# A change to a kernel

A Trainium2 kernel in raw Bass. Each change is traced through the code before it is run; then its result is given, and at the end why.

## The inputs

From the reference program:

~~~python
D_MODEL = 1024
BATCH = 1
SEQ = 512
DEPTH = 1
DEC_BATCH = 8
DEC_SEQ = 16
PAST_LEN = 256
CHUNK = 64
D_MIX = D_MODEL
D_CONV = D_MIX // 2
CONV_W = 3
N_HEADS = 8
HEAD_DIM = (D_MIX - D_CONV) // N_HEADS
N_KV_HEADS = 2
GROUP = N_HEADS // N_KV_HEADS
ROT_DIM = HEAD_DIM // 4
ROPE_THETA = 500000.0
N_IDX_HEADS = 8
IDX_DIM = 64
IDX_ROT_DIM = IDX_DIM // 4
TOP_K = 256
Q_BLOCK = 128
D_FF = 2816
EPS = 1e-6
SPLITS = (D_CONV, D_CONV, D_CONV,
          N_HEADS * HEAD_DIM, N_KV_HEADS * HEAD_DIM, N_KV_HEADS * HEAD_DIM,
          N_IDX_HEADS * IDX_DIM, IDX_DIM, N_IDX_HEADS)
D_IN = sum(SPLITS)
SPLIT_POINTS = tuple(int(s) for s in np.cumsum(SPLITS)[:-1])
kernel_name = 'hybrid_conv_dsa_macaron_stream_step'
_drawn_inputs = setup_inputs
def setup_inputs(seed: int = 0) -> dict:
    key = jax.random.key(seed)
    ks = jax.random.split(key, 24)
    f32 = jnp.float32
    nrm = lambda k, shape, s: jax.random.normal(k, shape, f32) * s
    gain = lambda k, n: 1.0 + nrm(k, (DEPTH, n), 0.02)
    return {
        'x_prompt': nrm(ks[0], (BATCH, SEQ, D_MODEL), 1.0),
        'x_sample': nrm(ks[1], (DEC_BATCH, DEC_SEQ, D_MODEL), 1.0),
        'cache_k': nrm(ks[2], (DEPTH, DEC_BATCH, PAST_LEN, N_KV_HEADS, HEAD_DIM), 1.0),
        'cache_v': nrm(ks[3], (DEPTH, DEC_BATCH, PAST_LEN, N_KV_HEADS, HEAD_DIM), 1.0),
        'cache_idx_k': nrm(ks[4], (DEPTH, DEC_BATCH, PAST_LEN, IDX_DIM), 1.0),
        'state_conv': nrm(ks[5], (DEPTH, DEC_BATCH, CONV_W - 1, D_CONV), 0.5),
        'ffn1_norm': gain(ks[6], D_MODEL),
        'ffn1_w_gate': nrm(ks[7], (DEPTH, D_MODEL, D_FF), D_MODEL ** -0.5),
        'ffn1_w_up': nrm(ks[8], (DEPTH, D_MODEL, D_FF), D_MODEL ** -0.5),
        'ffn1_w_down': nrm(ks[9], (DEPTH, D_FF, D_MODEL), D_FF ** -0.5),
        'mix_norm': gain(ks[10], D_MODEL),
        'w_in': nrm(ks[11], (DEPTH, D_MODEL, D_IN), D_MODEL ** -0.5),
        'conv_w': nrm(ks[12], (DEPTH, CONV_W, D_CONV), CONV_W ** -0.5),
        'q_norm': gain(ks[13], HEAD_DIM),
        'k_norm': gain(ks[14], HEAD_DIM),
        'idx_k_norm': gain(ks[15], IDX_DIM),
        'w_out': nrm(ks[16], (DEPTH, D_MIX, D_MODEL), D_MIX ** -0.5),
        'ffn2_norm': gain(ks[17], D_MODEL),
        'ffn2_w_gate': nrm(ks[18], (DEPTH, D_MODEL, D_FF), D_MODEL ** -0.5),
        'ffn2_w_up': nrm(ks[19], (DEPTH, D_MODEL, D_FF), D_MODEL ** -0.5),
        'ffn2_w_down': nrm(ks[20], (DEPTH, D_FF, D_MODEL), D_FF ** -0.5),
    }
def setup_inputs(seed=0):
    import zlib
    import numpy as np
    out = dict(_drawn_inputs(seed))
    spreads = {}
    factors = {'ffn1_norm': 3.549,
     'q_norm': 25.371,
     'k_norm': 8.607,
     'idx_k_norm': 3.037,
     'ffn2_norm': 8.0}
    for name, (base, spread) in spreads.items():
        noise = np.random.default_rng([zlib.crc32(name.encode()), seed]).standard_normal(out[name].shape)
        drawn = base * np.exp(spread * noise) if base else spread * noise
        out[name] = __import__('jax').numpy.asarray(drawn.astype(out[name].dtype))
    for name, factor in factors.items():
        out[name] = (out[name] * factor).astype(out[name].dtype)
    return out
~~~

## The kernel

This version passes the check below. Parts that the changes do not touch are left out, as marked.

~~~python
from contextlib import ExitStack
import numpy as np
import concourse.bass as bass
from concourse import mybir
F32 = mybir.dt.float32
F32R = mybir.dt.float32r
BF16 = mybir.dt.bfloat16
ALU = mybir.AluOpType
ACT = mybir.ActivationFunctionType
AX = mybir.AxisListType
P = 128
D = 1024
C = D // P
F = 2816
NF = F // P
SEQ, NB, NT, PAST = 512, 8, 16, 256
TOK = SEQ + NB * NT
TT = TOK // P
HALF = TOK // 2
HD = 64
# ... lines 21 to 26 left out
SD = PAST + P
TAKEN = -3.4e38
NEVER = -3.0e38
OFF = -1.0e30
# ... lines 31 to 36 stand in the diff
NJ = TT * len(TOK_N)
TOK_BANKS = (0, 1, 2, 3, 4, 5, 0, 1, 2, 3, 7, 0, 1, 2, 3)
X_PARTS = ((0, 1), (1, 2), (2, 4), (4, 6), (6, 8))
# ... lines 40 to 55 stand in the diff
        rbc = sb("rbc", [P, TOK])
        sqacc = sb("sqacc", [P, TOK])
# ... lines 58 to 75 left out
        ident_bf = bft[:, 8, :]
        gain = lambda s, c: sm[:, 8 * s + c:8 * s + c + 1]
# ... lines 78 to 91 stand in the diff
        qit_k = sb("qit_k", [P, 4 * TOK])
        q_all = sb("q_all", [P, NG * TOK])
        kt = sb("kt", [P, TOK])
        kit = sb("kit", [P, TOK])
        ikc_v = sb("ikc_v", [P, 2048])
# ... lines 97 to 104 stand in the diff
        stat = sb("stat", [P, 3 * 40])
        head_ss = sb("head_ss", [P, 55])
# ... lines 107 to 113 left out
        qt = q_all[:, 0:4 * SEQ].rearrange("p (j t) -> p j t", j=4)
        qt_s = q_all[:, 4 * SEQ:].rearrange("p (b j t) -> p j b t", b=NB, j=4)
# ... lines 116 to 122 stand in the diff
        rot = [(sqacc if n < 2 else sq)[:, 320 * (n % 2):320 * (n % 2) + 320] for n in range(4)]
        score_at = {1: 0, 2: 256, 3: 640, 4: 1152}
# ... lines 125 to 132 left out
        raw_in = [sem("raw_in0"), sem("raw_in1")]
# ... lines 134 to 137 left out
        quarter_hi = sem("quarter_hi")
        hi_ready = sem("hi_ready")
# ... lines 140 to 145 stand in the diff
        sq_added = sem("sq_added")
        colsum_done = sem("colsum_done")
# ... lines 148 to 152 left out
        glu_g_ready = sem("glu_g_ready")
        glu_free = sem("glu_free")
        tanh_ready = sem("tanh_ready")
        glu_m_ready = sem("glu_m_ready")
        hid_ready = sem("hid_ready")
        hh_ready = sem("hh_ready")
        hl_ready = sem("hl_ready")
        res_added = sem("res_added")
# ... lines 161 to 163 left out
        proj_evac = sem("proj_evac")
# ... lines 165 to 262 left out
        def wait_unit_used(eng, U):
            if U < U_TOK:
                eng.wait_ge(unit_done, U + 1)
# ... lines 266 to 269 left out
            else:
                eng.wait_ge(proj_job, NPROJ + 4 * (U - U_OUT) + 4)
# ... lines 272 to 279 left out
        def attended(buf, t):
# ... lines 281 to 286 stand in the diff
        @block.sync
        def _(sp):
            def load(U, slot, src, n, wait=True):
# ... lines 290 to 298 stand in the diff
                            load_x(sp, i + 1)
                    load(1, 1, gu[1], 2048, wait=False)
# ... lines 301 to 314 stand in the diff
                load(U, U % 2, wconv[n], 2048)
            for n, U in enumerate(range(U_OUT, U_FFN2)):
                load(U, U % 2, wout[n], 2048)
            sp.wait_ge(k_ready, 1)
            sp.wait_ge(ki_ready, 1)
            sp.wait_ge(conv_done, 4)
            sp.wait_ge(tok_evac, NJ)
            sp.dma_start(k_out, zkv[:, :, 0:128]).then_inc(kv_stored, 16)
# ... lines 323 to 329 stand in the diff
            sp.wait_ge(kv_stored, 64)
            sp.wait_ge(y_stored, 16 * C)
        @block.tensor
        def _(pe):
# ... lines 334 to 347 left out
            def column_sums(stage):
                pe.wait_ge(sq_added, (C - 1) * (stage + 1))
                for t in range(TT):
                    mm = pe.matmul(ps[:, 7, t:t + 1], sqacc[:, t * P:(t + 1) * P], ones[:, 0:1],
                                   start=True, stop=True)
                mm.then_inc(colsum_done, 1)
# ... lines 354 to 360 left out
            def glu_part(slot, m, c):
                b = 4 * slot + 2 * m
                return token_halves((b, b + 1), weight(wh, slot, 8 * m + c), weight(wl, slot, 8 * m + c),
                                    xh[:, c, :], xl[:, c, :], c == 0, c == C - 1)
            def glu_unit(slot):
                for m in range(2):
# ... lines 367 to 372 stand in the diff
                    order = [(f, j) for j in range(4) for f in range(2)]
                for f, j in order:
                    if first and f == 0:
                        pe.wait_ge(*bank_waits[j])
                    mm = token_halves((2 * j, 2 * j + 1), weight(wh, slot, 4 * f + j),
# ... lines 378 to 381 left out
                    if last and f == 1 and j < 3:
                        mm.then_inc(down_done, 1)
                mm.then_inc(unit_done, 1)
            def ffn(k):
                stage, base = 2 * k, U_FFN2 * k
                if k:
                    pe.wait_ge(lo_ready, base + 1)
                for part, (cs, m) in enumerate((cs, m) for cs in (range(0, 4), range(4, 8)) for m in range(2)):
                    if k == 0:
                        pe.wait_ge(*((part_lo, part + 1) if part < 3 else (lo_ready, 1)))
                    if k and cs[0] == 0:
                        pe.wait_ge(proj_evac, NPROJ + 2 * NOUT - 1 + m)
                    for c in cs:
# ... lines 395 to 397 left out
                        mm = glu_part(0, m, c)
                    if k and part == 2:
                        column_sums(stage)
                mm.then_inc(unit_done, 1)
                pe.wait_ge(lo_ready, base + 2)
# ... lines 403 to 408 left out
                pe.wait_ge(rbc_ready, stage + 1)
# ... lines 410 to 425 stand in the diff
                down(9, slot=1)
                down(10, last=True, slot=0)
                down(11, first=True, slot=1, bank_waits=[(res_added, C * k + j + 1) for j in range(4)])
# ... lines 429 to 436 left out
            def tok_part(g, half, t, i):
                U, J = U_TOK + 2 * g + half, TT * g + t
                c = 4 * half + i
                mm = three(ps[:, TOK_BANKS[J], 0:TOK_N[g]], xh[:, c, t * P:(t + 1) * P],
# ... lines 441 to 454 left out
            def turn_token_tile(job, pieces):
                wait_bank_free(pe, job)
                for i, piece in enumerate(pieces):
                    mm = pe.transpose(ps[:, bank(job), i * P:(i + 1) * P], piece, ident)
# ... lines 459 to 486 left out
            def proj_part(b, c):
                U = U_CONV + b // 2 if b < NPROJ else U_OUT + (b - NPROJ) // 4
# ... lines 489 to 665 left out
        def _(act):
            def copy(out, in_, scale=1.0):
                return nc.scalar.activation(out, in_, ACT.Copy, scale=scale)
            def split_hi(U, k, slot, n):
                act.wait_ge(raw_in[slot], 16 * (k + slot))
                copy(wh[:, slot, 0:n], raw[:, slot, 0:n]).then_inc(hi_ready, 1)
            def operand_hi(stage, c):
                copy(xh[:, c, :], x[:, c, :], scale=gain(stage, c)).then_inc(xh_ready, 1)
            def square(stage, c):
                if stage and c == 0:
                    act.wait_ge(bcast_done, stage)
                if c > 2:
                    act.wait_ge(sq_added, (C - 1) * stage + c - 2)
                dst = sqacc if c == 0 else (sq, sq_odd)[c % 2]
                nc.scalar.activation(dst[:, :], x[:, c, :], ACT.Square).then_inc(sq_ready, 1)
# ... lines 681 to 691 left out
            def ffn(k):
                base = U_FFN2 * k
                if k == 0:
                    act.wait_ge(small_in, 16)
                for c in range(C):
                    if k == 0:
                        act.wait_ge(x_in[x_part(c)], 16)
                    else:
                        act.wait_ge(proj_evac, NPROJ + NOUT + c + 1)
                        if c >= 4:
                            act.wait_ge(proj_job, NPROJ + 2 * NOUT)
# ... lines 703 to 707 left out
                    if k == 0 and c in (0, 1, 4, 5):
                        i = (0, 1, None, None, 2, 3)[c]
                        act.wait_ge(part_in[i], 16)
                        copy(first_part(wh, i), first_part(raw, i)).then_inc(part_hi if i < 3 else hi_ready, 1)
                if k:
                    mixer_hi(base + 1)
                else:
                    for c in range(2, 4):
                        square(0, c)
                    split_hi(1, 0, 1, 2048)
# ... lines 718 to 759 stand in the diff
            def tok_out(g, t):
                act.wait_ge(tok_job, TT * (2 * g + 1) + t + 1)
                s, p = rstd[:, t:t + 1], ps[:, TOK_BANKS[TT * g + t], :]
# ... lines 763 to 765 left out
                for a, b, dst in pieces:
                    ins = copy(dst, p[:, a:b], scale=s)
                ins.then_inc(tok_evac, 1)
            def turned_out(job, dst, n):
                wait_bank_full(act, job)
                src = ps[:, bank(job), 0:n * P]
                if len(dst.shape) == 3:
                    src = src.rearrange("p (j t) -> p j t", j=n)
                elif len(dst.shape) == 4:
                    src = src.rearrange("p (j b t) -> p j b t", j=n, b=NB)
                copy(dst, src).then_inc(bank_free[bank(job)], 1)
# ... lines 777 to 885 left out
        def _(dve):
# ... lines 887 to 891 left out
            def split_lo(n_ready, slot, n):
                dve.wait_ge(hi_ready, n_ready)
                dve.tensor_tensor(wl[:, slot, 0:n], raw[:, slot, 0:n], wh[:, slot, 0:n].bitcast(F32),
                                  ALU.subtract).then_inc(lo_ready, 1)
# ... lines 896 to 902 left out
            def operand_lo(stage, c):
                dve.wait_ge(xh_ready, C * stage + c + 1)
                dve.scalar_tensor_tensor(out=xl[:, c, :], in0=x[:, c, :], scalar=gain(stage, c),
                                         in1=xh[:, c, :].bitcast(F32), op0=ALU.mult, op1=ALU.subtract)\
                    .then_inc(xl_ready, 1)
# ... lines 908 to 919 left out
            def both(b):
                return ps[:, b:b + 2, 0:HALF]
            def halves(ap):
                return ap.rearrange("p (a b) -> p a b", a=2)
            def add_residual(c, b, scale):
                dve.scalar_tensor_tensor(out=halves(x[:, c, :]), in0=both(b), scalar=scale,
                                         in1=halves(x[:, c, :]), op0=ALU.mult, op1=ALU.add)\
                    .then_inc(res_added, 1)
            def ffn(k):
                base = U_FFN2 * k
                if k == 0:
                    for c in range(C):
                        operand_lo(0, c)
                        if c in (0, 1, 4, 5):
                            i = (0, 1, None, None, 2, 3)[c]
                            dve.wait_ge(*((part_hi, i + 1) if i < 3 else (hi_ready, 1)))
                            dve.tensor_tensor(first_part(wl, i), first_part(raw, i),
                                              first_part(wh, i).bitcast(F32), ALU.subtract)\
                                .then_inc(part_lo if i < 3 else lo_ready, 1)
                    split_lo(2, 1, 2048)
                else:
                    for c in range(4, C):
                        operand_lo(2, c)
                    mixer_lo(base + 1)
# ... lines 944 to 1002 stand in the diff
                if k == 0:
                    mixer_lo(U_TOK + 1)
            def rotate(z, n, ready):
# ... lines 1006 to 1014 left out
                ins = dve.tensor_tensor(x2, c, d, ALU.add)
                if ready is None:
                    link(ins)
                else:
                    ins.then_inc(ready, 1)
# ... lines 1020 to 1033 left out
            def add_head(t, h):
# ... lines 1035 to 1038 left out
                if h == 0:
                    ins = dve.tensor_scalar(s, r, w, None, ALU.mult)
# ... lines 1041 to 1305 left out
def tables():
# ... lines 1307 to 1313 left out
    return np.concatenate([np.eye(P, dtype=np.float32), cos, sin, same_t, spread, same_b, other], axis=1)
def bf_tables():
# ... lines 1316 to 1318 left out
    return np.concatenate([expand, np.eye(P, dtype=bool)[:, None, :]], axis=1).astype(mybir.dt.np(BF16))
def lay_out(i):
    a = {k: np.asarray(v) for k, v in i.items()}
# ... lines 1322 to 1330 stand in the diff
    tok = np.concatenate([w_in[:, 2816:2888], w_in[:, 2304:2816], w_in[:, 2048:2304], q], axis=1)
    starts = np.cumsum((0,) + TOK_N)
# ... lines 1333 to 1358 left out
OUTS = {"y_out": (P, C, TOK), "k_out": (P, TT, P), "v_out": (P, TT, P), "ik_out": (P, TT, HD),
        "conv_out": (P, 4, NB + 1, 2)}
def build(nc, arrays):
# ... lines 1362 to 1367 stand in the diff
    import concourse.bacc as bacc
# ... lines 1369 to 1381 left out
~~~

## The check

Each version is built for the chip and then run in the instruction-level simulator with its race detector on. The run must end, and the outputs must be finite and agree with the reference within bounds. A version can fail by a data race, a semaphore race, a deadlock, NaN or inf, wrong values, a read of memory that it has not written, or a refusal by the build. The simulator fills memory that was never written with NaN and refuses most reads of bytes that still belong to an earlier tile.

## Change 1, to the kernel above

~~~diff
--- before.py
+++ after.py
@@ -31,6 +31,12 @@
 MASKED = 1.0e30
 BIG = 3.0e38
 GU, DN = NF, NF
+PLAIN = 4
+PAIRS = (NF - PLAIN) // 2
+SETS = 2 * PAIRS
+TAIL = 16
+DOWN_ORDER = tuple(range(11)) + (0, 1, 4, 5, 2, 3, 6, 7, 8, 9, 10)
+Q4 = 4 * P
 UF = GU + DN
 U_TOK, U_CONV, U_OUT, U_FFN2 = UF, UF + 6, UF + 12, UF + 16
 TOK_N = (420, 420, 512)
@@ -40,16 +46,20 @@
 WARM_UP = 16
 NPROJ, NOUT = 12, 8
 def trunk(nc, xt, gu1, dn1, gu2, dn2, wtok, wconv, wout, small, gains, kcache, vcache, ikcache,
-          conv_past, tables, bf_tables, y_out, k_out, v_out, ik_out, conv_out):
+          conv_past, tables, bf_tables, x_keep, y_out, k_out, v_out, ik_out, conv_out):
     with ExitStack() as ctx:
         def sb(name, shape, dt=F32):
             return ctx.enter_context(nc.sbuf_tensor(name, shape, dt))
         def sem(name):
             return ctx.enter_context(nc.semaphore(name))
         ps = ctx.enter_context(nc.psum_tensor("ps", [P, 8, 512], F32))
+        with ExitStack() as operands_scope:
+            xr = operands_scope.enter_context(nc.sbuf_tensor("xr", [P, C, TOK], F32R))
         x = sb("x", [P, C, TOK])
-        xh = sb("xh", [P, C, TOK], F32R)
-        xl = sb("xl", [P, C, TOK], F32R)
+        with ExitStack() as operands_scope:
+            xh = operands_scope.enter_context(nc.sbuf_tensor("xh", [P, C, TOK], F32R))
+            xl = operands_scope.enter_context(nc.sbuf_tensor("xl", [P, C, TOK], F32R))
+        hid = sb("hid", [P, NF * TOK])
         raw = sb("raw", [P, 2, 2048])
         wh = sb("wh", [P, 2, 2048], F32R)
         wl = sb("wl", [P, 2, 2048], F32R)
@@ -78,14 +88,22 @@
         conv_w = lambda i, j: sm[:, 24 + 3 * i + j:25 + 3 * i + j]
         with ExitStack() as ffn_scope:
             fs = lambda name, shape, dt=F32: ffn_scope.enter_context(nc.sbuf_tensor(name, shape, dt))
-            hid = fs("hid", [P, NF * TOK])
-            glu_g = fs("glu_g", [P, TOK])
-            glu_t = fs("glu_t", [P, TOK])
+            with ExitStack() as sums_scope:
+                xd = sums_scope.enter_context(nc.sbuf_tensor("xd", [P, 5, 2, 2 * TOK], F32))
+            xs = fs("xs", [P, 5, 2, 2 * TOK], F32R)
+            sums = fs("sums", [P, 2 * Q4])
+            quart = fs("quart", [P, 4, HALF])
+            snap = fs("snap", [P, 3, HALF])
             glu_u = fs("glu_u", [P, TOK])
-            hh = fs("hh", [P, 2, 2 * TOK], F32R)
-            hl = fs("hl", [P, 2, 2 * TOK], F32R)
         sq_odd = glu_u
-        zq = sb("zq", [P, TT, 512])
+        glu_t = sqacc
+        hh, hl = xs[:, 0:2, 0, :], xs[:, 0:2, 1, :]
+        wh_flat = wh[:, :, :].rearrange("p s n -> p (s n)")
+        wl_flat = wl[:, :, :].rearrange("p s n -> p (s n)")
+        spare = hid[:, TAIL * TOK:]
+        zq = spare[:, 0:TT * 512].rearrange("p (t n) -> p t n", t=TT)
+        conv_g = spare[:, 4 * TOK:5 * TOK]
+        conv_v = spare[:, 5 * TOK:6 * TOK]
         zkv = sb("zkv", [P, TT, 256])
         zki = sb("zki", [P, TT, P])
         zwi = sb("zwi", [P, TT, 8])
@@ -97,8 +115,6 @@
         score = sb("score", [P, 256 + 384 + 512 + SD + PAD])
         mask = sb("mask", [P, 128 + 256 + 384 + 512 + SD], BF16)
         rp = sb("rp", [P, 2, 512])
-        conv_g = sb("conv_g", [P, TOK])
-        conv_v = sb("conv_v", [P, TOK])
         conv_b = sb("conv_b", [P, TOK])
         conv_u = sb("conv_u", [P, 2 + SEQ + NB * (NT + 2)])
         conv_o = sb("conv_o", [P, 4, TOK])
@@ -116,7 +132,7 @@
         kct = qit_k[:, 0:2048].rearrange("p (b s) -> p b s", b=NB)
         ikct = ikc_v[:, :].rearrange("p (b s) -> p b s", b=NB)
         vc = ikc_v[:, :].rearrange("p (b k d) -> p b k d", b=NB, k=2)
-        zq_flat = zq[:, :, :].rearrange("p t n -> p (t n)")
+        zq_flat = spare[:, 0:TT * 512]
         wt = zq_flat[:, 0:1024].rearrange("p (s n) -> p s n", s=2)
         late_rp = zq_flat[:, 1024:2048].rearrange("p (s n) -> p s n", s=2)
         att = zq_flat[:, 2048:2560]
@@ -140,6 +156,21 @@
         lo_ready = sem("lo_ready")
         unit_done = sem("unit_done")
         down_done = sem("down_done")
+        prod_done = sem("prod_done")
+        snap_ready = sem("snap_ready")
+        sum_ready = sem("sum_ready")
+        set_hi = sem("set_hi")
+        set_lo = sem("set_lo")
+        out_ready = sem("out_ready")
+        quart_tanh = sem("quart_tanh")
+        gated = sem("gated")
+        pair_hid = sem("pair_hid")
+        xn_ready = sem("xn_ready")
+        xt_ready = sem("xt_ready")
+        xo_hi = sem("xo_hi")
+        xo_lo = sem("xo_lo")
+        x_kept = sem("x_kept")
+        x_back = [sem("x_back0"), sem("x_back1")]
         xh_ready = sem("xh_ready")
         xl_ready = sem("xl_ready")
         sq_ready = sem("sq_ready")
@@ -281,6 +312,28 @@
             if t == 4:
                 return buf[:, 4:8, SEQ:TOK].rearrange("p g (b t) -> p b g t", b=NB)
             return buf[:, 4:8, t * P:(t + 1) * P]
+        def operand(i, part):
+            if i < 5:
+                return xs[:, i, part, :].rearrange("p (c t) -> p c t", c=4)
+            side = part if i == 5 else 1 - part
+            return xr[:, 4 * (i - 5):4 * (i - 4), HALF * side:HALF * (side + 1)]
+        def quadrant(i, j):
+            return x[:, 4 * i:4 * (i + 1), HALF * j:HALF * (j + 1)]
+        X_SOURCE = (quadrant(0, 0), quadrant(1, 0),
+                    *(xd[:, i, 1, :].rearrange("p (c t) -> p c t", c=4) for i in range(2, 5)),
+                    quadrant(1, 1), quadrant(1, 0))
+        RING = (0, 1, 2, 3, 4, 6, 5)
+        W_PARTS = ((0, 2), (2, 4), (6, 7), (4, 6))
+        def ring(buf, part):
+            a, b = W_PARTS[part]
+            return buf[:, Q4 * a:Q4 * b]
+        def set_source(slot, part):
+            if part == 1:
+                return sums[:, :]
+            a, b = ((0, 2), None, (1, 2), (2, 4))[part]
+            return raw[:, slot, Q4 * a:Q4 * b]
+        def pair_block(p):
+            return (TAIL + PLAIN + 2 * p) % NF
         def unit_n(U):
             return 4 * TOK_N[(U - U_TOK) // 2] if U < U_CONV else 2048
         block = ctx.enter_context(nc.Block())
@@ -290,9 +343,9 @@
                 if wait:
                     sp.wait_ge(lo_ready, U - 1)
                 sp.dma_start(raw[:, slot, 0:n], src).then_inc(raw_in[slot], 16)
-            def ffn(gu, dn, base):
-                first = 0
-                if base == 0:
+            def ffn(k, gu, dn, kept):
+                base = U_FFN2 * k
+                if k == 0:
                     for i in range(4):
                         sp.dma_start(first_part(raw, i), gu[0][:, part_cols(i)]).then_inc(part_in[i], 16)
                         if i:
@@ -301,14 +354,26 @@
                     for dst, src in ((tab[:, :], tables), (gn[:, :, :], gains), (bft[:, :, :], bf_tables),
                                      (cpast[:, :, :, :], conv_past)):
                         sp.dma_start(dst, src).then_inc(consts_in, 16)
-                    first = 1
-                with sp.Fori(first, GU // 2) as i:
+                else:
+                    for s in range(2):
+                        load(base + s, s, gu[s], 2048)
+                    for c in range(C):
+                        sp.wait_ge(proj_evac, NPROJ + NOUT + c + 1)
+                        sp.dma_start(kept[:, c, :], x[:, c, :]).then_inc(x_kept, 16)
+                with sp.Fori(1, GU // 2) as i:
                     for s in range(2):
                         load(base + 2 * i + s, s, gu[2 * i + s], 2048)
-                with sp.Fori(0, DN // 2) as i:
+                for v in range(4):
+                    load(base + GU + v, v % 2, dn[v], 1024)
+                sp.wait_ge(unit_done, UF * k + GU)
+                for v in range(4, 12):
+                    load(base + GU + v, v % 2, dn[v], 1024)
+                    c = v - 4
+                    sp.dma_start(x[:, c, :], kept[:, c, :]).then_inc(x_back[c // 4], 16)
+                with sp.Fori(6, DN // 2) as i:
                     for s in range(2):
                         load(base + GU + 2 * i + s, s, dn[2 * i + s], 1024)
-            ffn(gu1, dn1, 0)
+            ffn(0, gu1, dn1, xt)
             for n, U in enumerate(range(U_TOK, U_CONV)):
                 load(U, U % 2, wtok[n, :, 0:unit_n(U)], unit_n(U))
             for n, U in enumerate(range(U_CONV, U_OUT)):
@@ -323,7 +388,7 @@
             sp.dma_start(v_out, zkv[:, :, 128:256]).then_inc(kv_stored, 16)
             sp.dma_start(ik_out, zki[:, :, 0:HD]).then_inc(kv_stored, 16)
             sp.dma_start(conv_out, cstate[:, :, :, :]).then_inc(kv_stored, 16)
-            ffn(gu2, dn2, U_FFN2)
+            ffn(1, gu2, dn2, x_keep)
             for c in range(C):
                 sp.wait_ge(res_added, C + c + 1)
                 sp.dma_start(y_out[:, c, :], x[:, c, :]).then_inc(y_stored, 16)
@@ -367,6 +432,54 @@
                     for c in range(C):
                         mm = glu_part(slot, m, c)
                 mm.then_inc(unit_done, 1)
+            def partial(out, ah, al, bh, bl, first, last):
+                pe.matmul(out, ah, bh, start=first, stop=False, skip_group_check=True)
+                pe.matmul(out, ah, bl, start=False, stop=False, skip_group_check=True)
+                return pe.matmul(out, al, bh, start=False, stop=last, skip_group_check=True)
+            def product(slot, i, fresh, acc, last=True):
+                out, ah, al = ps[:, 4 * slot + acc, 0:HALF], wh_flat, wl_flat
+                bh, bl, at = operand(i, 0), operand(i, 1), Q4 * RING[i]
+                for c in range(4):
+                    w = slice(at + P * c, at + P * (c + 1))
+                    mm = partial(out, ah[:, w], al[:, w], bh[:, c, :], bl[:, c, :], fresh and c == 0, last and c == 3)
+                return mm
+            def set_unit(k, p, slot, first=False):
+                g = SETS * k + 2 * p + slot
+                U = U_FFN2 * k + PLAIN + 2 * p + slot
+                pe.wait_ge(set_lo, 3 * g + 1)
+                if first:
+                    pe.wait_ge(glu_free, PLAIN * k + 3 + slot)
+                    pe.wait_ge(xo_lo, 7 * k + 1)
+                elif slot == 0:
+                    pe.wait_ge(gated, 4 * (PAIRS * k + p))
+                else:
+                    pe.wait_ge(pair_hid, 4 * (PAIRS * k + p))
+                product(slot, 0, True, 0, last=False).then_inc(prod_done, 1)
+                if first:
+                    pe.wait_ge(xo_lo, 7 * k + 2)
+                product(slot, 1, True, 1).then_inc(prod_done, 1)
+                pe.wait_ge(set_lo, 3 * g + 2)
+                pe.wait_ge(snap_ready, 3 * g + 1)
+                if first:
+                    pe.wait_ge(xo_lo, 7 * k + 3)
+                product(slot, 2, False, 0, last=False).then_inc(prod_done, 1)
+                if first:
+                    pe.wait_ge(xo_lo, 7 * k + 4)
+                product(slot, 3, True, 2, last=False).then_inc(prod_done, 1)
+                pe.wait_ge(lo_ready, U + 1)
+                pe.wait_ge(snap_ready, 3 * g + 2)
+                if first:
+                    pe.wait_ge(xo_lo, 7 * k + 5)
+                product(slot, 4, False, 0, last=False).then_inc(prod_done, 1)
+                pe.wait_ge(set_lo, 3 * g + 3)
+                pe.wait_ge(snap_ready, 3 * g + 3)
+                if first:
+                    pe.wait_ge(xo_lo, 7 * k + 6)
+                product(slot, 5, False, 2).then_inc(prod_done, 1)
+                pe.wait_ge(out_ready, 3 * g + 2)
+                if first:
+                    pe.wait_ge(xo_lo, 7 * k + 7)
+                product(slot, 6, False, 0).then_inc(unit_done, 1)
             def down_unit(slot, first, last, bank_waits=None):
                 order = [(f, j) for f in range(2) for j in range(4)]
                 if last:
@@ -410,16 +523,21 @@
                 for c in range(C):
                     mm = glu_part(1, 1, c)
                 mm.then_inc(unit_done, 1)
-                with pe.Fori(1, GU // 2) as i:
+                for s in range(2):
+                    pe.wait_ge(lo_ready, base + s + 3)
+                    pe.wait_ge(glu_free, PLAIN * k + s + 1)
+                    glu_unit(s)
+                for s in range(2):
+                    set_unit(k, 0, s, first=True)
+                with pe.Fori(1, PAIRS) as i:
                     for s in range(2):
-                        pe.wait_ge(lo_ready, base + 2 * i + s + 1)
-                        pe.wait_ge(glu_free, GU * k + 2 * i + s - 1)
-                        glu_unit(s)
+                        set_unit(k, i, s)
                 def down(v, first=False, last=False, slot=0, bank_waits=None):
                     pe.wait_ge(lo_ready, base + GU + v + 1)
                     pe.wait_ge(hl_ready, DN * k + v + 1)
                     down_unit(slot, first, last, bank_waits)
-                down(0, first=True, slot=0, bank_waits=[(glu_free, GU * (k + 1) - (j < 2)) for j in range(4)])
+                down(0, first=True, slot=0, bank_waits=[(gated, 4 * PAIRS * (k + 1)) if j < 2 else (pair_hid, 4 * PAIRS * (k + 1))
+                                                   for j in range(4)])
                 with pe.Fori(0, 4) as i:
                     down(2 * i + 1, slot=1)
                     down(2 * i + 2, slot=0)
@@ -718,42 +836,123 @@
                     for c in range(4, C):
                         square(0, c)
                 rstd_out(2 * k)
-                def glu_step(u, half, s, n):
-                    act.wait_ge(unit_done, UF * k + u + 1)
-                    split_hi(None, base // 2 + half + 1, s, n)
-                    act.wait_ge(glu_g_ready, GU * k + u + 1)
-                    nc.scalar.activation(glu_t[:, :], glu_g[:, :], ACT.Tanh, scale=0.5).then_inc(tanh_ready, 1)
-                def hidden_hi(pair, tile_pair, s):
+                first = UF * k
+                def plain_tanh(u):
+                    act.wait_ge(glu_g_ready, PLAIN * k + u + 1)
+                    nc.scalar.activation(glu_t[:, :], hid[:, (TAIL + u) * TOK:(TAIL + u + 1) * TOK], ACT.Tanh,
+                                         scale=0.5).then_inc(tanh_ready, 1)
+                def operand_out(i, sem_, count):
+                    act.wait_ge(sem_, count)
+                    copy(operand(i, 0), X_SOURCE[i]).then_inc(xo_hi, 1)
+                def set_hi_of(p, slot, part):
+                    g, h = SETS * k + 2 * p + slot, base // 2 + PLAIN // 2 + p
+                    if part == 0:
+                        act.wait_ge(raw_in[slot], 16 * (h + slot))
+                    else:
+                        act.wait_ge(sum_ready, 4 * g + (None, 3, 4, 2)[part])
+                    copy(ring(wh_flat, part), set_source(slot, part))\
+                        .then_inc(hi_ready if part == 3 else set_hi, 1)
+                def snapshot(p, slot, i):
+                    g = SETS * k + 2 * p + slot
+                    act.wait_ge(prod_done, 6 * g + (1, 3, 4)[i])
+                    if not (isinstance(g, int) and g == 0):
+                        act.wait_ge(out_ready, 3 * g - (2, 0, 1)[i])
+                    copy(snap[:, i, :], ps[:, 4 * slot + (0, 0, 2)[i], 0:HALF]).then_inc(snap_ready, 1)
+                def quarter_tanh(p, i, block):
+                    if i < 3:
+                        act.wait_ge(out_ready, 3 * (SETS * k + 2 * p) + i + 1)
+                        src = hid[:, bass.ds(block * TOK + (0, TOK + HALF, HALF)[i], HALF)]
+                    else:
+                        act.wait_ge(unit_done, first + PLAIN + 2 * p + 1)
+                        src = ps[:, 0, 0:HALF]
+                    nc.scalar.activation(quart[:, i, :], src, ACT.Tanh, scale=0.5).then_inc(quart_tanh, 1)
+                def period(p, slot, block, ahead=True, early=False):
+                    g = SETS * k + 2 * p + slot
+                    gate = slot == 0
+                    np_, ns = (p, 1) if gate else (p + 1, 0)
+                    if not early:
+                        snapshot(p, slot, 0)
+                    if ahead:
+                        act.wait_ge(prod_done, 6 * g + 2)
+                        set_hi_of(np_, ns, 0)
+                    else:
+                        hidden_hi(0, 0)
+                        act.wait_ge(prod_done, 6 * g + 2)
+                        split_hi(None, (base + GU) // 2, 0, 1024)
+                    if gate:
+                        quarter_tanh(p, 0, block)
+                    if not early:
+                        snapshot(p, slot, 1)
+                        snapshot(p, slot, 2)
+                    if ahead:
+                        act.wait_ge(prod_done, 6 * g + 4)
+                        set_hi_of(np_, ns, 1)
+                    else:
+                        hidden_hi(1, 1)
+                    if gate:
+                        quarter_tanh(p, 1, block)
+                    if ahead:
+                        act.wait_ge(prod_done, 6 * g + 6)
+                        set_hi_of(np_, ns, 2)
+                    if gate:
+                        quarter_tanh(p, 2, block)
+                        quarter_tanh(p, 3, block)
+                    act.wait_ge(unit_done, first + PLAIN + 2 * p + slot + 1)
+                    if ahead:
+                        set_hi_of(np_, ns, 3)
+                    else:
+                        split_hi(None, (base + GU) // 2 + 1, 1, 1024)
+                def hidden_hi(tile_pair, s):
                     copy(hh[:, s, :], hid[:, bass.ds(tile_pair * 2 * TOK, 2 * TOK)]).then_inc(hh_ready, 1)
-                with act.Fori(0, GU // 2 - 1) as i:
+                act.wait_ge(unit_done, first + 1)
+                split_hi(None, base // 2 + 1, 0, 2048)
+                plain_tanh(0)
+                act.wait_ge(unit_done, first + 2)
+                split_hi(None, base // 2 + 1, 1, 2048)
+                plain_tanh(1)
+                operand_out(0, xn_ready, C * k + 4)
+                operand_out(1, xn_ready, C * (k + 1))
+                act.wait_ge(unit_done, first + 3)
+                set_hi_of(0, 0, 0)
+                set_hi_of(0, 0, 1)
+                operand_out(2, xt_ready, 4 * k + 2)
+                plain_tanh(2)
+                operand_out(3, xt_ready, 4 * k + 1)
+                operand_out(4, xt_ready, 4 * k + 4)
+                snapshot(0, 0, 0)
+                act.wait_ge(unit_done, first + 4)
+                set_hi_of(0, 0, 3)
+                set_hi_of(0, 0, 2)
+                operand_out(5, xt_ready, 4 * k + 4)
+                snapshot(0, 0, 1)
+                act.wait_ge(xo_lo, 7 * k + 6)
+                operand_out(6, xt_ready, 4 * k + 3)
+                snapshot(0, 0, 2)
+                plain_tanh(3)
+                period(0, 0, pair_block(0), early=True)
+                period(0, 1, pair_block(0))
+                with act.Fori(1, PAIRS - 1) as i:
                     for s in range(2):
-                        glu_step(2 * i + s, i, s, 2048)
-                act.wait_ge(hid_ready, GU * k + 2)
-                for s in range(2):
-                    glu_step(GU - 2 + s, GU // 2 - 1, s, 1024)
-                    act.wait_ge(hid_ready, GU * k + 2 * s + 2)
-                    hidden_hi(s, s, s)
+                        period(i, s, 2 * (i - 1))
+                period(PAIRS - 1, 0, pair_block(PAIRS - 1))
+                period(PAIRS - 1, 1, pair_block(PAIRS - 1), ahead=False)
                 def down_step(v, half, s, tile_pair):
-                    act.wait_ge(unit_done, UF * k + GU + v + 1)
+                    act.wait_ge(unit_done, first + GU + v + 1)
                     split_hi(None, (base + GU) // 2 + half + 1, s, 1024)
-                    hidden_hi(None, tile_pair, s)
+                    hidden_hi(tile_pair, s)
+                act.wait_ge(pair_hid, 4 * PAIRS * (k + 1))
                 with act.Fori(0, 4) as i:
                     for s in range(2):
                         down_step(2 * i + s, i, s, 2 * i + s + 2)
-                act.wait_ge(hid_ready, GU * (k + 1))
-                down_step(8, 4, 0, 10)
-                down_step(9, 4, 1, 0)
-                down_step(10, 5, 0, 1)
-                if k == 0:
-                    for c in range(4):
-                        act.wait_ge(res_added, c + 1)
-                        operand_hi(1, c)
-                    for c in range(4):
-                        square(1, c)
-                down_step(11, 5, 1, 2)
-                with act.Fori(0, 4) as i:
-                    for s in range(2):
-                        down_step(2 * i + 12 + s, i + 6, s, 2 * i + s + 3)
+                for v in range(8, DN - 2):
+                    down_step(v, v // 2, v % 2, DOWN_ORDER[v + 2])
+                    if k == 0 and v == 12:
+                        act.wait_ge(hl_ready, v + 3)
+                        for c in range(4):
+                            act.wait_ge(res_added, c + 1)
+                            operand_hi(1, c)
+                        for c in range(4):
+                            square(1, c)
                 if k == 0:
                     mixer_hi(U_TOK)
                     mixer_hi(U_TOK + 1)
@@ -944,59 +1143,195 @@
                 mean_squares(2 * k)
                 diagonals(2 * k)
                 dve.wait_ge(rbc_ready, 2 * k + 1)
-                def glu_step(u, s, n, first=False):
-                    e = GU * k + u
-                    if not first:
+                first = UF * k
+                def plain_out(u, s):
+                    e = PLAIN * k + u
+                    if e:
                         dve.wait_ge(hid_ready, e)
-                    dve.wait_ge(unit_done, UF * k + u + 1)
-                    dve.tensor_tensor(halves(glu_g[:, :]), both(4 * s), halves(rbc[:, :]), ALU.mult)\
-                        .then_inc(glu_g_ready, 1)
+                    dve.wait_ge(unit_done, first + u + 1)
+                    dve.tensor_tensor(halves(hid[:, (TAIL + u) * TOK:(TAIL + u + 1) * TOK]), both(4 * s),
+                                      halves(rbc[:, :]), ALU.mult).then_inc(glu_g_ready, 1)
                     dve.tensor_tensor(halves(glu_u[:, :]), both(4 * s + 2), halves(rbc[:, :]), ALU.mult)\
                         .then_inc(glu_free, 1)
-                    split_lo(base + u + 3, s, n)
+                def plain_hid(u):
+                    e, h = PLAIN * k + u, hid[:, (TAIL + u) * TOK:(TAIL + u + 1) * TOK]
                     dve.wait_ge(tanh_ready, e + 1)
-                    dve.scalar_tensor_tensor(out=glu_g[:, :], in0=glu_t[:, :], scalar=1.0, in1=glu_g[:, :],
+                    dve.scalar_tensor_tensor(out=h, in0=glu_t[:, :], scalar=1.0, in1=h,
                                              op0=ALU.add, op1=ALU.mult).then_inc(glu_m_ready, 1)
                     dve.wait_ge(glu_free, e + 1)
                     dve.wait_ge(glu_m_ready, e + 1)
-                    dve.tensor_tensor(hid[:, bass.ds(u * TOK, TOK)], glu_g[:, :], glu_u[:, :], ALU.mult)\
-                        .then_inc(hid_ready, 1)
+                    dve.tensor_tensor(h, h, glu_u[:, :], ALU.mult).then_inc(hid_ready, 1)
+                def normalised(c):
+                    dve.scalar_tensor_tensor(out=x[:, c, :], in0=x[:, c, :], scalar=gain(2 * k, c), in1=rbc[:, :],
+                                             op0=ALU.mult, op1=ALU.mult).then_inc(xn_ready, 1)
+                def operand_rest(i):
+                    dve.wait_ge(xo_hi, 7 * k + i + 1)
+                    dve.tensor_tensor(operand(i, 1), X_SOURCE[i], operand(i, 0).bitcast(F32), ALU.subtract)\
+                        .then_inc(xo_lo, 1)
+                def token_sum(out, a, b):
+                    dve.tensor_tensor(out, a, b, ALU.subtract).then_inc(xt_ready, 1)
+                def weight_sum(p, slot, i):
+                    g, h = SETS * k + 2 * p + slot, base // 2 + PLAIN // 2 + p
+                    a = [raw[:, slot, Q4 * n:Q4 * (n + 1)] for n in range(4)]
+                    s2, s1 = sums[:, 0:Q4], sums[:, Q4:2 * Q4]
+                    if i == 0:
+                        dve.wait_ge(raw_in[slot], 16 * (h + slot))
+                        if not (isinstance(g, int) and g == 0):
+                            dve.wait_ge(set_lo, 3 * g - 1)
+                        ins = dve.tensor_tensor(s1, a[2], a[3], ALU.add)
+                    elif i == 1:
+                        dve.wait_ge(sum_ready, 4 * g + 1)
+                        ins = dve.tensor_tensor(a[2], a[0], a[2], ALU.subtract)
+                    elif i == 2:
+                        ins = dve.tensor_tensor(s2, s1, a[0], ALU.subtract)
+                    else:
+                        dve.wait_ge(set_lo, 3 * g + 1)
+                        dve.wait_ge(sum_ready, 4 * g + 3)
+                        ins = dve.tensor_tensor(a[1], a[1], s2, ALU.subtract)
+                    ins.then_inc(sum_ready, 1)
+                def set_rest(p, slot, part):
+                    g = SETS * k + 2 * p + slot
+                    if part == 3:
+                        dve.wait_ge(hi_ready, base + PLAIN + 2 * p + slot + 1)
+                    else:
+                        dve.wait_ge(set_hi, 3 * g + part + 1)
+                    dve.tensor_tensor(ring(wl_flat, part), set_source(slot, part),
+                                      ring(wh_flat, part).bitcast(F32), ALU.subtract)\
+                        .then_inc(lo_ready if part == 3 else set_lo, 1)
+                def hid_at(block, i):
+                    return hid[:, bass.ds(block * TOK + (0, TOK + HALF, HALF, TOK)[i], HALF)]
+                def out_of(p, slot, i, block):
+                    g = SETS * k + 2 * p + slot
+                    dve.wait_ge(prod_done, 6 * g + (2, 5, 6)[i])
+                    dve.wait_ge(snap_ready, 3 * g + (1, 3, 2)[i])
+                    if slot:
+                        dve.wait_ge(gated, 4 * (PAIRS * k + p) + i + 1)
+                    dve.tensor_tensor(quart[:, i, :] if slot else hid_at(block, i),
+                                      ps[:, 4 * slot + (1, 0, 2)[i], 0:HALF], snap[:, (0, 2, 1)[i], :], ALU.add)\
+                        .then_inc(out_ready, 1)
+                def gate_or_mul(p, slot, i, block):
+                    g, h = SETS * k + 2 * p + slot, hid_at(block, i)
+                    fourth = ps[:, 4 * slot, 0:HALF]
+                    if i == 3:
+                        dve.wait_ge(unit_done, first + PLAIN + 2 * p + slot + 1)
+                    else:
+                        dve.wait_ge(out_ready, 3 * g + i + 1)
+                    if slot == 0:
+                        dve.wait_ge(quart_tanh, 4 * (PAIRS * k + p) + i + 1)
+                        dve.scalar_tensor_tensor(out=h, in0=quart[:, i, :], scalar=1.0,
+                                                 in1=fourth if i == 3 else h, op0=ALU.add, op1=ALU.mult)\
+                            .then_inc(gated, 1)
+                    else:
+                        dve.wait_ge(gated, 4 * (PAIRS * k + p) + i + 1)
+                        dve.tensor_tensor(h, fourth if i == 3 else quart[:, i, :], h, ALU.mult)\
+                            .then_inc(pair_hid, 1)
+                def period(p, slot, block, ahead=True, early=False):
+                    np_, ns = (p, 1) if slot == 0 else (p + 1, 0)
+                    if ahead and not early:
+                        weight_sum(np_, ns, 0)
+                    out_of(p, slot, 0, block)
+                    if early:
+                        out_of(p, slot, 1, block)
+                        weight_sum(np_, ns, 0)
+                    if ahead:
+                        set_rest(np_, ns, 0)
+                        weight_sum(np_, ns, 1)
+                        weight_sum(np_, ns, 2)
+                    else:
+                        hidden_lo(0, 0, 0)
+                        split_lo(base + GU + 1, 0, 1024)
+                    gate_or_mul(p, slot, 0, block)
+                    if ahead:
+                        set_rest(np_, ns, 1)
+                        weight_sum(np_, ns, 3)
+                    else:
+                        hidden_lo(1, 1, 1)
+                    if not early:
+                        out_of(p, slot, 1, block)
+                    out_of(p, slot, 2, block)
+                    gate_or_mul(p, slot, 1, block)
+                    if ahead:
+                        set_rest(np_, ns, 2)
+                    if early:
+                        plain_hid(3)
+                    gate_or_mul(p, slot, 2, block)
+                    gate_or_mul(p, slot, 3, block)
+                    if ahead:
+                        set_rest(np_, ns, 3)
+                    else:
+                        split_lo(base + GU + 2, 1, 1024)
                 def hidden_lo(pair, tile_pair, s):
                     dve.wait_ge(hh_ready, DN * k + pair + 1)
                     dve.tensor_tensor(hl[:, s, :], hid[:, bass.ds(tile_pair * 2 * TOK, 2 * TOK)],
                                       hh[:, s, :].bitcast(F32), ALU.subtract).then_inc(hl_ready, 1)
-                glu_step(0, 0, 2048, first=(k == 0))
-                glu_step(1, 1, 2048)
-                with dve.Fori(1, GU // 2 - 1) as i:
+                plain_out(0, 0)
+                split_lo(base + 3, 0, 2048)
+                plain_hid(0)
+                if k:
+                    dve.wait_ge(x_kept, 16 * C)
+                for c in range(4):
+                    normalised(c)
+                plain_out(1, 1)
+                split_lo(base + 4, 1, 2048)
+                plain_hid(1)
+                operand_rest(0)
+                for c in range(4, C):
+                    normalised(c)
+                for i in range(3):
+                    weight_sum(0, 0, i)
+                operand_rest(1)
+                token_sum(X_SOURCE[3], quadrant(0, 1), quadrant(0, 0))
+                dve.wait_ge(xt_ready, 4 * k + 1)
+                dve.wait_ge(xn_ready, C * (k + 1))
+                token_sum(X_SOURCE[2], quadrant(1, 1), X_SOURCE[3])
+                dve.wait_ge(xt_ready, 4 * k + 2)
+                dve.wait_ge(xo_lo, 7 * k + 2)
+                token_sum(quadrant(1, 0), quadrant(1, 0), X_SOURCE[2])
+                plain_out(2, 0)
+                set_rest(0, 0, 0)
+                set_rest(0, 0, 1)
+                dve.wait_ge(xt_ready, 4 * k + 3)
+                operand_rest(2)
+                plain_hid(2)
+                operand_rest(3)
+                token_sum(X_SOURCE[4], quadrant(1, 1), quadrant(0, 1))
+                weight_sum(0, 0, 3)
+                dve.wait_ge(xt_ready, 4 * (k + 1))
+                operand_rest(4)
+                plain_out(3, 1)
+                set_rest(0, 0, 3)
+                set_rest(0, 0, 2)
+                operand_rest(5)
+                operand_rest(6)
+                period(0, 0, pair_block(0), early=True)
+                period(0, 1, pair_block(0))
+                with dve.Fori(1, PAIRS - 1) as i:
                     for s in range(2):
-                        glu_step(2 * i + s, s, 2048)
-                for s in range(2):
-                    glu_step(GU - 2 + s, s, 1024)
-                    hidden_lo(s, s, s)
+                        period(i, s, 2 * (i - 1))
+                period(PAIRS - 1, 0, pair_block(PAIRS - 1))
+                period(PAIRS - 1, 1, pair_block(PAIRS - 1), ahead=False)
                 def down_step(v, s, tile_pair):
                     split_lo(base + GU + v + 3, s, 1024)
                     hidden_lo(v + 2, tile_pair, s)
                 def add_half(half):
+                    dve.wait_ge(x_back[half], 64 * (k + 1))
                     for j in range(4):
                         if j < 3:
                             dve.wait_ge(down_done, 3 * (2 * k + half) + j + 1)
                         else:
-                            dve.wait_ge(unit_done, UF * k + GU + DN // 2 * (half + 1))
+                            dve.wait_ge(unit_done, first + GU + DN // 2 * (half + 1))
                         add_residual(4 * half + j, 2 * j, 0.25)
+                dve.wait_ge(pair_hid, 4 * PAIRS * (k + 1))
                 with dve.Fori(0, 4) as i:
                     for s in range(2):
                         down_step(2 * i + s, s, 2 * i + s + 2)
-                down_step(8, 0, 10)
-                down_step(9, 1, 0)
-                add_half(0)
-                down_step(10, 0, 1)
-                if k == 0:
-                    for c in range(4):
-                        operand_lo(1, c)
-                down_step(11, 1, 2)
-                with dve.Fori(0, 4) as i:
-                    for s in range(2):
-                        down_step(2 * i + 12 + s, s, 2 * i + s + 3)
+                for v in range(8, DN - 2):
+                    if v == 10:
+                        add_half(0)
+                    down_step(v, v % 2, DOWN_ORDER[v + 2])
+                    if k == 0 and v == 12:
+                        for c in range(4):
+                            operand_lo(1, c)
                 if k == 0:
                     mixer_lo(U_TOK)
                 add_half(1)
@@ -1322,9 +1657,13 @@
     x_all = np.concatenate([a["x_prompt"].reshape(SEQ, D), a["x_sample"].reshape(NB * NT, D)])
     def gate_up(g, u):
         both = np.stack([g[0], u[0]]).reshape(2, C, P, NF, P)
-        return both.transpose(3, 2, 0, 1, 4).reshape(NF, P, 2 * C * P)
+        plain = both[:, :, :, :PLAIN].transpose(3, 2, 0, 1, 4).reshape(PLAIN, P, 2 * C * P)
+        sets = both[:, :, :, PLAIN:].reshape(2, C, P, PAIRS, 2, P)
+        return np.concatenate([plain, sets.transpose(3, 0, 2, 4, 1, 5).reshape(SETS, P, 2 * C * P)])
     def down(w):
-        return w[0].reshape(NF // 2, 2, P, 2, 4, P).transpose(3, 0, 2, 1, 4, 5).reshape(DN, P, 8 * P)
+        blocks = w[0].reshape(NF, P, 2, 4, P)[[(b - TAIL) % NF for b in range(NF)]]
+        units = blocks.reshape(NF // 2, 2, P, 2, 4, P).transpose(3, 0, 2, 1, 4, 5)
+        return np.concatenate([units[0], units[1][list(DOWN_ORDER[11:])]]).reshape(DN, P, 8 * P)
     w_in = a["w_in"][0]
     gb, gc, xv = (w_in[:, 512 * n:512 * (n + 1)] for n in range(3))
     q = w_in[:, 1536:2048].reshape(D, 2, NG, HD).transpose(0, 2, 1, 3).reshape(D, 512)
@@ -1362,6 +1701,7 @@
     args = {n: nc.dram_tensor(n, v.shape, mybir.dt.from_np(v.dtype), kind="ExternalInput").ap()
             for n, v in arrays.items()}
     args |= {n: nc.dram_tensor(n, s, F32, kind="ExternalOutput").ap() for n, s in OUTS.items()}
+    args["x_keep"] = nc.dram_tensor("x_keep", (P, C, TOK), F32, kind="Internal").ap()
     trunk(nc, **args)
     return nc
 def kernel(**inputs):
~~~

### Trace

1. The hunks, in order.
 - Constants: PLAIN=4, PAIRS=9, SETS=18, TAIL=16, DOWN_ORDER, Q4=512.
 - Allocation: `xr` is placed and released under `x`; `xh`, `xl` are placed and released under `hid` (22 blocks of 640 words). `xs`/`xd`, `sums`, `quart`, `snap` and `glu_u` sit in the ffn scope. `zq`, `conv_g` and `conv_v` become `hid` blocks 16 to 21, and `glu_t` becomes `sqacc`.
 - Fifteen semaphore names are new, with helpers `operand`, `quadrant`, `ring`, `set_source`, `pair_block`.
 - SP: `ffn` keeps x in DRAM, loads raw slots in `Fori(1, 11)`, then restores x.
 - PE: `product` and `set_unit` write banks 4*slot+0..2.
 - ACT and DVE: four plain units, then nine pairs of set units, then 22 down steps in DOWN_ORDER.
 - Host: gate/up and down weights are rearranged; `x_keep` is an internal DRAM tensor.

2. Overlay of `hid` on `xh`/`xl`. TOK=640, so `xh` is 5120 words, blocks 0..7, and `xl` is blocks 8..15. Plain units write blocks 16..19. `pair_block` gives 20 for p=0, 0 for p=1 and 14 for p=8. Are `xh`/`xl` still being read when block 0 is written? Pair 1 follows plain unit 3's `unit_done`, and of the FFN's units only the plain ones read `xh`/`xl`. Closed.

3. Mixer operands written back in FFN1. At v=12 ACT writes `xh` c 0..3 (blocks 0..3, tile pairs 0 and 1), and DVE writes `xl` c 0..3 (blocks 8..11, pairs 4 and 5). DOWN_ORDER at 11..14 is 0, 1, 4, 5. `act.wait_ge(hl_ready, v + 3)` is 15, so index 14 has been read by both engines. Closed.

4. Down weights. Host block b is `(b - 16) % 22`: b=16 gives 0, b=20 gives 4, b=0 gives 6. That agrees with plain u at 16+u and pair 1 at block 0. The second half uses `DOWN_ORDER[11:]`, matching the order of `hidden_hi`. Consistent.

5. Restoring x. `sp.wait_ge(unit_done, UF * k + GU)` holds the reload of x until every set unit has read `xr`. For k=1 the DMA into `x_keep` must have landed before the reload reads it. DVE waits `x_kept` 16*8=128 before `normalised`, and unit 22 depends on that through `xo_lo`. `add_half` waits `x_back[half]` at 64*(k+1), four DMAs of 16 per k. Closed.

6. In-place x operands. Operand 5 uses `xr[0:4]`, high part in side 0 and low part in side 1. Operand 6 uses `xr[4:8]`, high part in side 1. Does `operand_out(6)` overwrite quadrant(1,1) while DVE still reads it for operand 5? `act.wait_ge(xo_lo, 7 * k + 6)` is met by `operand_rest(5)`. Closed. The low part of operand 6 replaces its own source elementwise.

7. Startup cycles. ACT `snapshot(0,0,0)` waits `prod_done` 1. PE gives that after `glu_free` 3, `set_lo` 1 and `xo_lo` 1, and DVE gives those from `plain_out(2)`, `set_rest(0,0,0)` and `operand_rest(0)`. `prod_done` 3 and 4 need `xo_lo` 3 and 4, `set_lo` 2 and `snap_ready` 1, all issued earlier in both queues. No cycle appears.

8. Raw slot counts, k=0. Unit 0 came through `part_in`, so `raw_in[0]` is 16 at unit 2 and 32 at unit 4. `set_hi_of(0,0,0)` waits 16*(2+0)=32, and slot 1 for unit 5 waits 16*3=48, since unit 1's load counts there. The numbers agree.

9. When may a raw slot be refilled? SP's `load` does `sp.wait_ge(lo_ready, U - 1)`. Count `lo_ready`: unit 0 gives 1, `split_lo(2, 1, 2048)` gives 2, `split_lo(base + 3, ...)` 3, `split_lo(base + 4, ...)` 4. The first set is unit 4; its part 3 increments through `.then_inc(lo_ready if part == 3 else set_lo, 1)`, reaching 5. Loading U=6 (i=3, s=0) waits exactly 5 and writes `raw[:, 0, 0:2048]`. So part 3 of a set frees its raw slot, and every other read of that slot must precede it.

10. Steady `period`: DVE issues `set_rest` 0, 1, 2, 3. Part 2 comes from `raw[:, slot, 512:1024]`, and part 3 follows it. ACT is the same: `set_hi_of` part 2 and then part 3, and DVE part 2 waits on `set_hi`. For units 5 (period(0,0)) through 21, the release comes after the last raw read. Closed there.

11. First set, g=0, written by hand. DVE issues `set_rest(0, 0, 3)` and then `set_rest(0, 0, 2)`; ACT issues `set_hi_of(0, 0, 3)` and then `set_hi_of(0, 0, 2)`. Does anything keep U=6 out of raw slot 0 until part 2 is read? DVE part 3 waits only `hi_ready` 5, which ACT part 3 gives, and on completion raises `lo_ready` to 5. SP then issues the DMA for U=6. ACT's part 2 copy reads `raw[:, 0, 512:1024]` after its part 3, and DVE's part 2 waits `set_hi` 3 and subtracts from the same bytes. SP waits on neither `set_hi` nor `set_lo`. Its preceding load, U=5, needed only 4.

12. Could some other wait order it? `set_hi_of(0,0,2)` waits `sum_ready` 4, given by `weight_sum(0,0,3)`, which rewrites `a[1]` in place. That orders the reader behind the sum and puts nothing on SP. SP runs ahead freely: its queue holds only load waits until the GU wait. The Trainium skill says engines have separate instruction streams synchronized only through semaphores. The DMA write of `raw[0]` is therefore unordered with two reads, and a landed write would replace the summed quarter with unit 6's raw weights. The same hand order recurs at k=1 with base 60: unit 64's part 3 frees U=66.

13. Operand legality. Snapshots and gates take at most one PSUM tensor input: `ps` with `snap`, or `fourth` with `quart`/`h`. PSUM is read by ACT and DVE and written by PE only. `product` spans 320 columns in one bank. No refusal is visible. Freed large buffers (separate `xh`/`xl`, `zq`, `conv_g`, `conv_v`) offset the new ones, though the full total cannot be formed.

14. Weighing. Layouts, counts and the startup order hold up. The one failure found is the raw slot 0 refill released by part 3 of the first set before part 2 has been read. The DMA latency may hide it in values, but no semaphore orders the pair, so the race detector should report it first. The forecast is a data race on `raw`.

Verdict before the run: it fails with a data race (chance of passing: 13 in 100).

### Result

The version failed with a data race.

~~~text
RaceCondition: Single-core race (core 0)
WRITE(raw) without proper synchronization with prior op READ(raw) which is DVE instruction #56, but this WRITE is only synchronized with DVE instructions through #55. The current op is SDMA packets on HWDGE queue of SP (qSPDynamicHW) engines 0,1,2,3,4,5,6,7,8,9,10,11,12,13,14,15 (#16 on engine 0).
Prior Instruction I-6646 : DVE TensorTensor wait:S[set_hi]>=3 out=[dt.float32r@wl_set+3072:[[4096, 128], [1, 512]]] in=[dt.float32@raw_set+512:[[4096, 128], [1, 512]], dt.float32@wh_set+3072:[[4096, 128], [1, 512]]] op=AluOpType.subtract  update:S[set_lo]++1
Current Instruction I-78 :  SP DMACopy out=[dt.float32@raw_set:[[4096, 128], [1, 2048]], R64[SP_bcreg0_lo:SP_bcreg0_hi]] in=[dt.float32@gu1_set:R[SP_tmp_76][[2048, 128], [1, 2048]], R64[SP_bcreg0_lo:SP_bcreg0_hi]] queue=qSPDynamicHW mode=Copy oob_is_err=True cce_op=AluOpType.bypass single_packet=False ant_dge_precooked=True  update:S[raw_in0]+=16
~~~

## Trying a fix

Step 11 found this fault: DVE #56 is `set_rest(0, 0, 2)`, waiting `set_hi` 3 on `raw[512:1024]`; #55 is part 3. Part 2 must come before the part that raises `lo_ready`, on both engines, as in `period`. The same two lines serve `k=1`.

~~~diff
--- before.py
+++ after.py
@@ -922,6 +922,6 @@
                 snapshot(0, 0, 0)
                 act.wait_ge(unit_done, first + 4)
+                set_hi_of(0, 0, 2)
                 set_hi_of(0, 0, 3)
-                set_hi_of(0, 0, 2)
                 operand_out(5, xt_ready, 4 * k + 4)
                 snapshot(0, 0, 1)
@@ -1300,6 +1300,6 @@
                 operand_rest(4)
                 plain_out(3, 1)
+                set_rest(0, 0, 2)
                 set_rest(0, 0, 3)
-                set_rest(0, 0, 2)
                 operand_rest(5)
                 operand_rest(6)
~~~

With part 3 last, its `lo_ready` increment follows both reads of part 2, so the load of unit 6 is ordered. All counts stay the same. Part 2 on ACT waits `sum_ready` 4, which `weight_sum(0, 0, 3)` gives before DVE reaches `plain_out(3, 1)`, so no cycle arises. Both ring parts are free after `unit_done` 4. The remaining risk is a second fault later in this large change, in the overlays on `hid` or the restored `x`. Chance of passing: 72 in 100.

The patched version deadlocked.

~~~text
DeadlockException: Deadlock detected!
simulate(): machine quiescent with 7 timeline(s) still parked — deadlock:
  Core 0: DVE waits for ACT, ACT waits for SP, SP waits for DVE.
  The program has branches, so an instruction said to be still to come may never run.
  Core 0: DVE is stuck at I-7002 (TensorTensor, kernel.py:1093): hi_ready (Sem118) is 23 and must be >= 24. ACT I-5540 (Activation, kernel.py:786) would add 1, but ACT is stuck at it; 56 more instructions would add to it.
  Core 0: ACT is stuck at I-5540 (Activation, kernel.py:786): raw_in1 (Sem109) is 192 and must be >= 208. SP I-96 (DMACopy, kernel.py:345) would add 16, but SP is stuck at it; 22 more instructions would add to it.
[cut]
~~~

### A second try, on top of the first

The `raw` race is gone: the run passes the first set and stops at another fault that it hid. The message, cut at its end, shows ACT wanting `raw_in1` at 208 while it stands at 192. Odd units 1 to 23 are twelve loads of 16, so 192 means that unit 23 has arrived. In `period(..., ahead=False)`, `split_hi(None, (base + GU) // 2 + 1, 1, 1024)` waits 16 * (12 + 1) = 208, which only unit 25's load gives. That load waits `lo_ready` 24 in SP; DVE gives it after `hi_ready` 24, which this ACT copy would raise. `split_hi` adds the slot itself, so slots 0 and 1 of units 22 and 23 share the index `(base + GU) // 2`, as in `down_step`. The repair drops the extra 1, for both values of `k`.

~~~diff
--- before.py
+++ after.py
@@ -902,5 +902,5 @@
                         set_hi_of(np_, ns, 3)
                     else:
-                        split_hi(None, (base + GU) // 2 + 1, 1, 1024)
+                        split_hi(None, (base + GU) // 2, 1, 1024)
                 def hidden_hi(tile_pair, s):
                     copy(hh[:, s, :], hid[:, bass.ds(tile_pair * 2 * TOK, 2 * TOK)]).then_inc(hh_ready, 1)
~~~

The wait becomes 192 at `k=0` and 16 * 42 = 672 at `k=1`, in each case exactly the count after the load of the unit being split. ACT then raises `hi_ready` to 24, DVE raises `lo_ready` to 24, and SP goes on. The `down_step` indices from unit 24 on already agree. What remains untested is the reload of `x`, the mixer operands over `hid`, and the second FFN, any of which could still hold a race. Chance of passing: 70 in 100.

The patched version passed the check.

The run confirms the two reordered pairs and the new `raw_in` count together; it was not a run on a chip. Both faults are cured. Part 3 of the first set now queues behind part 2 on ACT and DVE, which gives up the earlier release to product 4. In the first try, "must come before the part that raises `lo_ready`" is too strong: an SP wait for `set_lo` 3 would also order the load.

## Why change 1 failed

By the Trainium skill's page "Trainium Architecture — The Big Picture", engines run separate instruction streams, ordered only through semaphores. In the old `glu_step` one `split_lo` read all that a slot's load had brought and only then raised `lo_ready`, so SP's single wait covered every read.

The deadlock has its own rule: a wait may ask only for loads that can be issued without it. The old `glu_step` gave both slots of the last pair one index.

A chip has no other ordering either. If the DMA lands early, unit 6's raw weights replace the summed quarter. Whether timing would hide that is not run.

The trace in hindsight. The forecast was right, by the real cause. Steps 9 to 12 decided it. The first result confirms the missing order for DVE's read; for ACT's it is likely.

Step 14 is false in "Layouts, counts and the startup order hold up". The last period's `split_hi(None, (base + GU) // 2 + 1, 1, 1024)` asked for one load too many, and the deadlock after the first try shows it. Step 8 counted only the first two sets. The patched version drops the extra 1 and passes.

To carry over. When one part's semaphore frees a shared load buffer, check every hand-ordered prologue for reads issued after that part that the loader does not wait for in some other way, and recount the DMA waits at the hand-over out of the loop as well as at its start.
